# A change to a kernel

A Trainium2 kernel in raw Bass. Each change is traced through the code before it is run; then its result is given, and at the end why.

## The inputs

From the reference program:

~~~python
D_MODEL = 1024
BATCH = 1
SEQ = 2048
DEPTH = 2
DEC_BATCH = 1
DEC_SEQ = 64
PAST_LEN = 1024
CHUNK = 64
Q_BLOCK = 128
EPS = 1e-6
ROPE_BASE = 10000.0
MLA_HEADS = 8
QK_NOPE = 64
QK_ROPE = 32
V_HEAD = 64
Q_LORA = 384
KV_LORA = 256
M_HEADS = 4
M_DK = 64
M_DV = 128
G_HEADS = 8
G_DK = 128
G_DV = 128
CONV_W = 4
MIX_A = MLA_HEADS * V_HEAD + M_HEADS * M_DV
MIX_C = G_HEADS * G_DV
G_CONV_CH = 2 * G_HEADS * G_DK + G_HEADS * G_DV
IN_A_SIZES = (Q_LORA, KV_LORA, QK_ROPE, M_HEADS * M_DK, M_HEADS * M_DK, M_HEADS * M_DV,
              M_HEADS, M_HEADS, M_HEADS * M_DV, MIX_A)
IN_C_SIZES = (G_CONV_CH, G_HEADS, G_HEADS, MIX_C)
IN_A_DIM = sum(IN_A_SIZES)
IN_C_DIM = sum(IN_C_SIZES)
kernel_name = 'hybrid_mla_mlstm_gdn_stream_step'
~~~

## The kernel

This version passes the check below. Parts that the changes do not touch are left out, as marked.

~~~python
from contextlib import ExitStack
import concourse.bass as bass
from concourse import mybir
F32 = mybir.dt.float32
ALU = mybir.AluOpType
ACT = mybir.ActivationFunctionType
AXX = mybir.AxisListType.X
P = 128
D = 1024
SEQ = 2048
DEC = 64
PAST = 1024
KD = D // P
NT = SEQ // P
# ... lines 15 to 21 left out
GH, GD, GC = 8, 128, 3072
# ... lines 23 to 31 left out
class Chain:
    def __init__(self, eng, sem, per_round=0):
        self.eng, self.sem, self.n, self.base, self.k = eng, sem, per_round, 0, 0
    def round(self, t):
        assert self.k in (0, self.n), (self.k, self.n)
        self.base, self.k = t * self.n, 0
    def link(self, ins):
        self.k += 1
        ins.then_inc(self.sem, 1)
        self.eng.wait_ge(self.sem, self.base + self.k)
# ... lines 42 to 53 left out
        self.nc, self.K, self.layer = nc, K, layer
# ... lines 55 to 63 left out
    def load(self, sp, w, b):
        sp.dma_start(self.gate[:, :], b[2 * D:3 * D].partition_broadcast(2)).then_inc(self.bias_in, 16)
        for j in range(3):
            sp.dma_start(self.w[j][:, :, :], w[:, j * D:(j + 1) * D].rearrange("(k p) n -> p k n", p=P)).then_inc(self.w_in[j], 16)
# ... lines 68 to 88 left out
        nc, K, ch, mt = self.nc, self.K, Chain(dve, self.own), self.mt
# ... lines 90 to 104 left out
        ch.link(nc.vector.tensor_tensor(K["scale"][:, self.layer, :, :], mt[:, 8:16, :],
                                        K["cols"][:, g0:g0 + 8].unsqueeze(2).broadcast_to([P, 8, 2]), ALU.mult))
def setup(nc, io, sc, K):
    with ExitStack() as ctx:
        def sb(name, shape):
            return ctx.enter_context(nc.sbuf_tensor(name, shape, F32))
# ... lines 111 to 116 left out
        consts_in, vec_in, bcast_in, cols_done, cols_out, silu_t, silu_done, own, zeroed, zero_set, pad_stored = (
            nc.alloc_semaphore(f"p0_{n}") for n in
            ("consts_in", "vec_in", "bcast_in", "cols_done", "cols_out", "silu_t", "silu_done", "own", "zeroed",
             "zero_set", "pad_stored"))
# ... lines 121 to 185 left out
        for dst, c0 in ((wk, 0), (wv, DN)):
            sp.dma_start(dst[:, k, :].rearrange("p (h d) -> p h d", d=DN),
                         w[k * P:(k + 1) * P, :, c0:c0 + DN]).then_inc(loaded, 16)
def project_a(nc, io, sc, K):
    with ExitStack() as ctx:
        def sb(name, shape):
            return ctx.enter_context(nc.sbuf_tensor("a_" + name, shape, F32))
        def sem(name):
            return nc.alloc_semaphore("a_" + name)
# ... lines 195 to 201 left out
        junk = sb("junk", [P, D])
# ... lines 203 to 210 left out
        qT = sb("qT", [DQ, H, P])
        kT = sb("kT", [DQ, H, P])
# ... lines 213 to 216 left out
        pst = [ctx.enter_context(nc.psum_tensor(f"a_pst{i}", [P, 4, P], F32)) for i in range(2)]
# ... lines 218 to 232 left out
        act_own, dve_own = sem("act_own"), sem("dve_own")
# ... lines 234 to 298 left out
            def claim(name, t):
                b, c = slot(name, t)
                if later(c - 1):
                    pe.wait_ge(freed[b], c - 1)
                return bank[b], filled[b]
# ... lines 304 to 386 left out
            def take(name, t):
                b, c = slot(name, t)
                act.wait_ge(filled[b], c)
                return bank[b], freed[b]
# ... lines 391 to 455 left out
            def take(name, t):
                b, c = slot(name, t)
                dve.wait_ge(filled[b], c)
                return bank[b], freed[b]
# ... lines 460 to 529 left out
def project_past(nc, io, sc, K):
    with ExitStack() as ctx:
        def sb(name, shape):
            return ctx.enter_context(nc.sbuf_tensor("b_" + name, shape, F32))
        def sem(name):
            return nc.alloc_semaphore("b_" + name)
# ... lines 536 to 540 left out
        kT = sb("kT", [DQ, H, PAST])
        v = sb("v", [P, NP, H * DV])
        mod = Modulation(nc, ctx, K, "b_", 1)
        pst, psr, psv, psk = (ctx.enter_context(nc.psum_tensor(f"b_ps{i}", [P, 512], F32)) for i in range(4))
# ... lines 545 to 606 left out
def attend(nc, io, sc, K):
    with ExitStack() as ctx:
        def sb(name, shape):
            return ctx.enter_context(nc.sbuf_tensor("c_" + name, shape, F32))
        def sem(name):
            return nc.alloc_semaphore("c_" + name)
        HALF = 8
        kT = sb("kT", [DQ, H, SEQ + DEC])
# ... lines 615 to 620 left out
        sums = [sb(f"sums{u}", [P, H, 2]) for u in range(2)]
# ... lines 622 to 626 left out
        pst = [ctx.enter_context(nc.psum_tensor(f"c_pst{i}", [P, 4, P], F32)) for i in range(2)]
# ... lines 628 to 634 left out
        scored, expd, part_max, row_max, masked = (
            sem(n) for n in ("scored", "expd", "part_max", "row_max", "masked"))
# ... lines 637 to 644 left out
        tiles = {t: -(-keys[t] // P) for t in order}
# ... lines 646 to 728 left out
            def scores(s):
                t, h = head(s)
                n, k = rows(t), at(t)
                if t == TS:
                    pe.wait_ge(s_keys_in[h], 32)
                elif h == 0 and t % 4 == 0:
                    pe.wait_ge(keys_in[t // 4], 16)
                if h == 0:
                    pe.wait_ge(q_in[k % 2], 16 * (k // 2 + 1))
                for i in range(pieces[t]):
                    if before_at[s, i]:
                        pe.wait_ge(expd, before_at[s, i])
                    c0, c1 = i * HALF * P, min((i + 1) * HALF * P, keys[t])
                    for a in range(c0, c1, 512):
                        b = min(a + 512, c1)
                        o = place[s, i] * HALF * P + a - c0
                        mm = nc.tensor.matmul(ps[:n, o:o + b - a], q[k % 2][:, h, :n],
                                              kT[:, h, col0[t] + a:col0[t] + b], start=True, stop=True)
                    mm.then_inc(scored, 1)
# ... lines 748 to 888 left out
def mlstm(nc, io, sc, K):
    with ExitStack() as ctx:
        def sb(name, shape):
            return ctx.enter_context(nc.sbuf_tensor("m_" + name, shape, F32))
        def sem(name):
            return nc.alloc_semaphore("m_" + name)
        w_out = sb("w_out", [P, KD, D])
        gate = sb("gate", [P, 2, D])
        qk = [sb(f"qk{u}", [P, 512]) for u in range(2)]
# ... lines 898 to 913 left out
        sq = sb("sq", [P, MH, P])
        ex = [sb(f"ex{u}", [P, 16]) for u in range(2)]
        qT = sb("qT", [MK, MH, P])
        kT = sb("kT", [MK, MH, P])
# ... lines 918 to 937 left out
        ident, upto, after, negm, ones = (K["consts"][:, j, :] for j in (0, 1, 2, 4, 6))
# ... lines 939 to 949 left out
        def claim(pe, name, t):
            b, c = at(name, t)
            if later(c - 1):
                pe.wait_ge(freed[b], c - 1)
            return bank[b], filled[b]
        def take(eng, name, t):
            b, c = at(name, t)
            eng.wait_ge(filled[b], c)
            return bank[b], freed[b]
        def used(eng, name, t):
            b, c = at(name, t)
            eng.wait_ge(freed[b], c)
# ... lines 962 to 1139 left out
        def _(act):
# ... lines 1141 to 1144 left out
            def split_heads(dst, o, n, free, scale=1.0):
                nc.scalar.activation(dst[:, 0:MH:2, :n], by_head(o[0:MK, 0:2 * P], n), ACT.Copy, scale=scale)
                nc.scalar.activation(dst[:, 1:MH:2, :n], by_head(o[MK:P, 0:2 * P], n), ACT.Copy,
                                     scale=scale).then_inc(free, 1)
# ... lines 1149 to 1159 left out
            def body(t, u, i, nxt):
# ... lines 1161 to 1166 left out
                for h in range(MH):
                    ins = nc.scalar.activation(e[:n, h, :n], e[:n, h, :n], ACT.Exp, bias=g[u][:n, h:h + 1])
# ... lines 1169 to 1176 left out
        def _(dve):
# ... lines 1178 to 1209 left out
            def residual(t, u, half):
# ... lines 1211 to 1218 left out
                ins = nc.vector.tensor_tensor(xo[:n, c], xo[:n, c], x[u][:n, c], ALU.add)
# ... lines 1220 to 1289 left out
def project_c(nc, io, sc, K):
    with ExitStack() as ctx:
        def sb(name, shape):
            return ctx.enter_context(nc.sbuf_tensor("d_" + name, shape, F32))
        def sem(name):
            return nc.alloc_semaphore("d_" + name)
        NB = GC // P
        W = 4 * P
# ... lines 1298 to 1301 left out
        hT = [sb(f"hT{u}", [P, KD, W]) for u in range(2)]
        past = [sb(f"past{s}", [P, 3, NB]) for s in range(2)]
        prow = sb("prow", [3 * NB, P])
        xb = [sb(f"xb{u}", [P, 3 + W]) for u in range(2)]
# ... lines 1306 to 1312 stand in the diff
        pst = [ctx.enter_context(nc.psum_tensor(f"d_pst{i}", [P, 4, P], F32)) for i in range(2)]
        bank = [ctx.enter_context(nc.psum_tensor(f"d_bank{i}", [P, 512], F32)) for i in range(3)]
        tok = [ctx.enter_context(nc.psum_tensor(f"d_tok{i}", [P, 4, P], F32)) for i in range(2)]
        psc = ctx.enter_context(nc.psum_tensor("d_psc", [P, 512], F32))
        filled = [sem(f"filled{b}") for b in range(3)]
        freed = [sem(f"freed{b}") for b in range(3)]
        turned = [sem(f"turned{b}") for b in range(2)]
        turned_out = [sem(f"turned_out{b}") for b in range(2)]
# ... lines 1321 to 1326 stand in the diff
        tailT, tail_out, tail_stored = sem("tailT"), sem("tail_out"), sem("tail_stored")
        x_in = sem("x_in")
# ... lines 1329 to 1331 left out
        ident, ones = (K["consts"][:, CONST_NAMES.index(n), :] for n in ("ident", "ones"))
        parts = [(c, c + 4 * P) for c in range(0, GC, 4 * P)] + [(GC, W_C)]
        w_sem = [sem(f"w_in{j}") for j in range(len(parts))]
        ROUNDS = [[TS]] + [list(range(r, r + 4)) for r in range(0, NT, 4)]
# ... lines 1336 to 1342 left out
        work, late = [Item("norm", 0), Item("x", 0)], []
        def put_block(r, b):
            turn = Item("turn", r, b)
# ... lines 1346 to 1377 left out
        turns = [w for w in work if w.kind == "turn"]
        xs_items = [w for w in work if w.kind == "x"]
        norms = [w for w in work if w.kind == "norm"]
        zs = [w for w in work if w.kind == "z"]
        banked = [w for w in work if w.kind in ("block", "z", "ab")]
        for group in (blocks, turns, xs_items, norms, zs):
            for k, w in enumerate(group):
                w.k = k
        for k, w in enumerate(banked):
            w.bank, w.held = k % 3, k // 3 + 1
# ... lines 1388 to 1400 stand in the diff
        block = ctx.enter_context(nc.Block())
        @block.sync
        def _(sp):
            sp.dma_start(prow[:, :], io["state_gdn_conv"].rearrange("j (b p) -> (j b) p", p=P)).then_inc(past_in, 16)
            for j, (c0, c1) in enumerate(parts):
                if j >= 2:
                    sp.wait_ge(w_sem[j - 2], 16)
                sp.dma_start(w_in[:, :, c0:c1], io["c_w_in"][:, c0:c1].rearrange("(k p) n -> p k n", p=P)).then_inc(w_sem[j], 16)
# ... lines 1409 to 1419 left out
                    dst = sc["g_qT" if w.a < GH else "g_kT"][t0:t0 + w.tiles, :, w.a % GH, 0:w.n]
# ... lines 1421 to 1432 left out
        def _(pool):
# ... lines 1434 to 1440 left out
            for w in work:
# ... lines 1442 to 1448 left out
                elif w.kind == "block":
# ... lines 1450 to 1455 left out
                    nc.gpsimd.tensor_copy(xb[u][:, 0:3], ends).then_inc(headed, 1)
                    pool.wait_ge(freed[w.bank], w.held)
# ... lines 1458 to 1468 stand in the diff
            pe.wait_ge(past_in, 16)
            nc.tensor.transpose(psc[:, 0:3 * NB], prow[:, :], ident[0:3 * NB, 0:3 * NB]).then_inc(pastT, 1)
            for w in work:
                n = w.n
                if w.kind in ("block", "z", "ab"):
                    if w.r == 0:
                        pe.wait_ge(w_sem[w.a // 4 if w.kind == "block" else -1], 16)
# ... lines 1476 to 1493 left out
                elif w.kind in ("z", "ab"):
                    c0, width = (GC + 16 + w.b * 512, 512) if w.kind == "z" else (GC, 16)
                    for k in range(KD):
                        mm = nc.tensor.matmul(o[:n, 0:width], hT[w.r % 2][:, k, w.a * P:w.a * P + n],
                                              w_in[:, k, c0:c0 + width], start=(k == 0), stop=(k == KD - 1))
                    mm.then_inc(filled[w.bank], 1)
                elif w.kind == "turn":
                    if w.a >= GH:
                        u = w.v % 2
                        pe.wait_ge(silu_done, w.k + 1)
                        if w.v >= 2:
                            pe.wait_ge(turned_out[u], w.v // 2)
# ... lines 1506 to 1512 stand in the diff
                        else:
                            pe.wait_ge(past_set, 1)
                        if tails:
# ... lines 1516 to 1526 stand in the diff
                    if w.r > 0:
                        pe.wait_ge(tail_out, 1)
                    nc.tensor.transpose(psc[0:3 * NB, 0:P], past[SAMPLE if w.r == 0 else PROMPT][:, :, :].rearrange("p j b -> p (j b)"),
# ... lines 1530 to 1535 stand in the diff
                if w.kind == "norm":
# ... lines 1537 to 1539 left out
                    nc.scalar.activation(xn[:n, :], x[:n, :], ACT.Square, scale=float(D) ** -0.5,
                                         accum_out=xs[:n, 0:1]).then_inc(x_squared, 1)
                    act.wait_ge(x_squared, w.k + 1)
                elif w.kind == "x":
                    s = SAMPLE if w.r == 0 else PROMPT
                    for k in range(KD):
                        if k % 4 == 0:
                            act.wait_ge(xT_done, 2 * w.k + 1 + k // 4)
                        ins = nc.scalar.activation(hT[w.r % 2][:, k, w.a * P:w.a * P + n], pst[k // 4][:, k % 4, :n],
                                                   ACT.Identity, bias=K["shift"][:, 1, k, s:s + 1],
                                                   scale=K["scale"][:, 1, k, s:s + 1])
                        if k % 4 == 3:
                            ins.then_inc(hT_done, 1)
                elif w.kind == "block":
# ... lines 1554 to 1558 left out
                    nc.scalar.activation(xb[u][:, 3:3 + w.w], bank[w.bank][:, 0:w.w], ACT.Copy).then_inc(freed[w.bank], 1)
                    act.wait_ge(convolved, w.k + 1)
                    if w.k >= 1:
                        act.wait_ge(silu_done, w.k)
                    nc.scalar.activation(th[:, 0:w.w], cv[:, 0:w.w], ACT.Tanh).then_inc(tanhed, 1)
                elif w.kind == "z":
# ... lines 1565 to 1568 left out
                    nc.scalar.activation(tz[:n, :], bank[w.bank][:n, :], ACT.Tanh, scale=0.5).then_inc(z_tanh, 1)
# ... lines 1570 to 1575 stand in the diff
                elif w.kind == "tails":
# ... lines 1577 to 1580 left out
                    nc.scalar.activation(prow[:, :], psc[0:3 * NB, 0:P], ACT.Copy).then_inc(tail_out, 1)
# ... lines 1582 to 1586 left out
        def _(dve):
# ... lines 1588 to 1592 left out
            for w in work:
# ... lines 1594 to 1601 left out
                elif w.kind == "block":
# ... lines 1603 to 1609 left out
                    for j in range(1, CW):
                        ins = nc.vector.scalar_tensor_tensor(cv[:, 0:w.w], xb[u][:, j:j + w.w], tap[j],
                                                             cv[:, 0:w.w], ALU.mult, ALU.add)
                        if j < CW - 1:
                            ch.link(ins)
                    ins.then_inc(convolved, 1)
                    dve.wait_ge(tanhed, w.k + 1)
                    if w.k >= 2:
# ... lines 1618 to 1629 stand in the diff
                                          psc[:n, c0:c0 + 8 * m].rearrange("p (j e) -> p j e", e=8)[:, :, 0]).then_inc(sums_out, 1)
                elif w.kind == "z":
# ... lines 1632 to 1636 left out
                elif w.kind == "ab":
# ... lines 1638 to 1640 left out
def local(nc, io, sc, K):
    with ExitStack() as ctx:
        def sb(name, shape):
            return ctx.enter_context(nc.sbuf_tensor("l_" + name, shape, F32))
        def sem(name):
            return nc.alloc_semaphore("l_" + name)
        GR = range(2)
        LAG = 9
        NB = 4
# ... lines 1650 to 1664 stand in the diff
        prod = sb("prod", [P, 2048])
# ... lines 1666 to 1670 left out
        u16 = sb("u16", [P, NT + 1, 2 * GH])
# ... lines 1672 to 1692 stand in the diff
            a = i + LAG
            work += [("X32", i), ("E", a), ("TT32", i), ("KK0", a), ("X64", i), ("KK1", a), ("TT64", i), ("qk", a)]
# ... lines 1695 to 1701 stand in the diff
        def claim(pe, name, i):
            k = use[name, i]
            if k >= 8:
                pe.wait_ge(freed[k % 8], k // 8)
            return bank[k % 8], filled[k % 8]
        def done(eng, name, i):
            k = use[name, i]
            eng.wait_ge(filled[k % 8], k // 8 + 1)
        def take(eng, name, i):
            done(eng, name, i)
            return bank[use[name, i] % 8], freed[use[name, i] % 8]
        def used(eng, name, i):
            k = use[name, i]
            eng.wait_ge(freed[k % 8], k // 8 + 1)
        def heads(c):
            return slice(4 * c, 4 * c + 4)
        def view(o, m=P):
            return o[:, :].rearrange("p (h m) -> p h m", m=m)
# ... lines 1720 to 1722 left out
        block = ctx.enter_context(nc.Block())
# ... lines 1724 to 1741 stand in the diff
                b, j = IN_BATCH[i]
                if j == 0 and b >= 2:
                    sp.wait_ge(T_ready, b - 1)
                sp.wait_ge(st_D[i % 2], 64 * (i // 2 + 1))
                sp.dma_start(B[b % 2][j * 32:(j + 1) * 32, 0:SQ * SQ], sc["g_D"][TL[i]]).then_inc(B_in[b % 2], 16)
            def store_batch(b):
                n, m0 = 32 * len(BATCH[b]), 32 * BATCH[b][0]
                sp.wait_ge(T_ready, b + 1)
                sp.dma_start(sc["g_T"][m0:m0 + n, :], T[b % 2][:n, 0:SQ * SQ]).then_inc(st_T, 16)
                sp.wait_ge(TT_ready, b + 1)
                sp.dma_start(sc["g_TTd"][m0:m0 + n, :], TT[:n, :]).then_inc(st_TT, 16)
# ... lines 1753 to 1774 left out
            def next_levels(i):
# ... lines 1776 to 1779 left out
                        load_levels(x)
# ... lines 1781 to 1788 stand in the diff
                if a == 5:
# ... lines 1790 to 1796 stand in the diff
                    gather(a - 1)
                next_levels(i)
# ... lines 1799 to 1806 stand in the diff
                sp.wait_ge(st_D[u], 64 * n)
            for v in range(RING):
                sp.wait_ge(st_out[v], 32 * len(range(v, TILES, RING)))
        @block.tensor
        def _(pe):
            def products(name, i, left, right):
                o, fill = claim(pe, name, i)
                c = int(name[-1])
# ... lines 1815 to 1829 stand in the diff
                pe.wait_ge(lv_in[v], LV * (i // RING + 1))
                used(pe, "KK1", i)
# ... lines 1832 to 1835 left out
                mm.then_inc(fill, 1)
            def level32_out(i):
                v, x = i % RING, Xe[i % 2]
                o, fill = claim(pe, "TT32", i)
# ... lines 1840 to 1845 left out
                o, fill = claim(pe, "T10", i)
# ... lines 1847 to 1850 left out
            def level64(i):
                v = i % RING
                o, fill = claim(pe, "X64", i)
# ... lines 1854 to 1857 left out
                mm.then_inc(fill, 1)
            def level64_out(i):
                v = i % RING
                o, fill = claim(pe, "TT64", i)
                used(pe, "X64", i)
                used(pe, "TT32", i)
                for h in range(GH):
                    mm = nc.tensor.matmul(o[0:64, h * 64:(h + 1) * 64], X64[i % 2][64:128, h, :], TTo[v][64:128, h, 64:128],
                                          start=True, stop=True)
# ... lines 1867 to 1884 stand in the diff
                    level32_out(i)
                elif name == "X64":
# ... lines 1887 to 1890 left out
        def _(act):
            nc.scalar.activation(ea[:, :], K["a_log"], ACT.Exp).then_inc(par_a, 1)
            act.wait_ge(par_d, 1)
            nc.scalar.activation(soft[:, :, :], soft[:, :, :], ACT.Exp, scale=-1.0).then_inc(par_a, 1)
            act.wait_ge(par_a, 2)
            nc.scalar.activation(soft[:, :, :], soft[:, :, :], ACT.Ln, bias=1.0).then_inc(par_a, 1)
            nc.scalar.activation(lr[:, :, :], lr[:, :, :], ACT.Ln).then_inc(par_a, 1)
# ... lines 1898 to 1915 stand in the diff
                    done(act, "T10", i - 2)
                for r, q in PAIRS:
                    ins = nc.scalar.activation(Xe[i % 2][quarter(q), :, :], o[quarter(q), 0:GH * SQ].rearrange(
                        "p (h m) -> p h m", m=SQ), ACT.Copy)
                ins.then_inc(free, 1)
            def level32_out(i):
                o, free = take(act, "T10", i)
                nc.scalar.activation(Tc[i % RING][quarter(1), :, 0:SQ], o[quarter(1), 0:GH * SQ].rearrange(
                    "p (h m) -> p h m", m=SQ), ACT.Copy).then_inc(free, 1)
            def level64(i):
# ... lines 1926 to 1928 left out
                nc.scalar.activation(X64[i % 2][64:128, :, :], view(o, 64)[64:128], ACT.Copy).then_inc(free, 1)
# ... lines 1930 to 1941 stand in the diff
                if b >= 1:
                    act.wait_ge(st_TT, 16 * b)
                nc.scalar.activation(TT[:n, :].rearrange("p (s i) -> p s i", i=SQ),
                                     T[b % 2][:n, 0:SQ * SQ].rearrange("p (i s) -> p s i", s=SQ), ACT.Copy).then_inc(TT_ready, 1)
            for name, i in work:
                if name == "E":
# ... lines 1948 to 1955 stand in the diff
                    level32(i)
                elif name == "TT32":
                    level32_out(i)
                elif name == "X64":
                    level64(i)
                elif name == "TT64":
                    level64_out(i)
                    if i == 12:
# ... lines 1964 to 2005 stand in the diff
            NTH = [P, NT + 1, GH]
            ch.link(nc.vector.tensor_tensor(u16[:, :, 0:GH], K["abb"][:, :, 0:GH], K["dt_b"].unsqueeze(1).broadcast_to(NTH), ALU.add))
            ch.link(nc.vector.tensor_scalar(u16[:, :, GH:], K["abb"][:, :, GH:], -1.0, None, ALU.mult))
            ch.link(nc.vector.tensor_scalar(lr[:, :, :], K["ss"][:, :, GH:], EPS, None, ALU.add))
            nc.vector.scalar_tensor_tensor(soft[:, :, :], u16[:, :, :], -1.0, u16[:, :, :], ALU.mult, ALU.max).then_inc(par_d, 1)
            ch.link(nc.vector.tensor_scalar(K["eq"][:, :, :], K["ss"][:, :, 0:GH], EPS, EPS * GD, ALU.add, ALU.mult))
            dve.wait_ge(par_a, 4)
            ch.link(nc.vector.scalar_tensor_tensor(soft[:, :, :], u16[:, :, :], 0.0, soft[:, :, :], ALU.max, ALU.add))
            nc.vector.scalar_tensor_tensor(lb[:, :, :], soft[:, :, GH:], -1.0, lr[:, :, :], ALU.mult, ALU.subtract).then_inc(par_d, 1)
            ch.link(nc.vector.tensor_tensor(gg[:, :, :], soft[:, :, 0:GH], ea[:, :].unsqueeze(1).broadcast_to(NTH), ALU.mult))
# ... lines 2016 to 2034 stand in the diff
                for i in range(1, 8):
                    w = prod[:n, 0:4 * i * i].rearrange("p (q c j) -> p q c j", c=i, j=i)
                    inv.link(nc.vector.tensor_tensor(
                        w, Tq[:, :, 0:i, 0:i].rearrange("p q j c -> p q c j"),
                        Bq[:, :, 0:i, i].unsqueeze(2).broadcast_to([n, 4, i, i]), ALU.mult))
                    inv.link(nc.vector.tensor_reduce(Tq[:, :, i, 0:i], w, AXX, ALU.add))
            def at_block(a, n, r0, c0, rows_, cols_):
                return a[:n, 0:SQ * SQ].rearrange("p (s i) -> p s i", i=SQ)[:, r0:r0 + rows_, c0:c0 + cols_]
            def contract(n, out, left, right, i, c, j, last=None):
# ... lines 2044 to 2047 left out
                ins = nc.vector.tensor_reduce(out, w, AXX, ALU.add)
# ... lines 2049 to 2058 left out
            def blocks32(b, n, step):
# ... lines 2060 to 2064 left out
                else:
                    contract(n, at_block(T[b % 2], n, 16, 0, 8, 16), at_block(T[b % 2], n, 16, 16, 8, 8), x[:, 0:8, :], 8, 16, 8)
                    contract(n, at_block(T[b % 2], n, 24, 0, 8, 16), at_block(T[b % 2], n, 24, 16, 8, 16), x, 8, 16, 16, T_ready)
            def invert(b, step):
# ... lines 2069 to 2074 stand in the diff
                    blocks8(b, n)
                elif step == 1:
# ... lines 2077 to 2079 left out
            def level32_out(i):
                o, free = take(dve, "TT32", i)
                for r, q in PAIRS:
                    ins = nc.vector.tensor_copy(TTo[i % RING][quarter(r), :, quarter(q)],
                                                o[quarter(r), 0:GH * SQ].rearrange("p (h m) -> p h m", m=SQ))
                ins.then_inc(free, 1)
            def solve(a):
                b, step = (a - 1) // 4, (a - 1) % 4
                if 0 <= b < len(BATCH):
                    invert(b, step)
# ... lines 2090 to 2097 stand in the diff
                solve(a)
            for i in range(13, TILES):
                level32_out(i)
def recur(nc, io, sc, K):
    with ExitStack() as ctx:
        def sb(name, shape):
            return ctx.enter_context(nc.sbuf_tensor("r_" + name, shape, F32))
        def sem(name):
            return nc.alloc_semaphore("r_" + name)
        GR = range(2)
        TILES = NT + 1
# ... lines 2109 to 2111 left out
        kT, qT, TT, aT, z, ke, vb = ([sb(f"{n}{u}", [P, GH, P]) for u in range(2)]
# ... lines 2113 to 2115 left out
        S = [sb(f"S{s}", [P, GH, P]) for s in range(2)]
# ... lines 2117 to 2126 left out
        kT_in, qT_in, TT_in, aT_in, kv_in, z_in, x_in = (
            [sem(f"{n}_in{u}") for u in range(2)] for n in ("kT", "qT", "TT", "aT", "kv", "z", "x"))
# ... lines 2129 to 2134 left out
        sx, nk = K["sx"], K["nk"]
# ... lines 2136 to 2148 left out
        def claim(pe, name, t):
            b = BANK[name]
            if count[name, t] > 1:
                pe.wait_ge(freed[b], count[name, t] - 1)
            return bank[b], filled[b]
        def take(eng, name, t):
            done(eng, name, t)
            return bank[BANK[name]], freed[BANK[name]]
        def done(eng, name, t):
            eng.wait_ge(filled[BANK[name]], count[name, t])
        def used(eng, name, t):
            eng.wait_ge(freed[BANK[name]], count[name, t])
        def heads(c):
            return slice(4 * c, 4 * c + 4)
        def view(o):
            return o[:, :].rearrange("p (h m) -> p h m", m=P)
# ... lines 2165 to 2177 left out
        def _(sp):
# ... lines 2179 to 2239 left out
        def _(pe):
            def products(name, t, c, left, right):
                o, filled_ = claim(pe, f"{name}{c}", t)
                for h in range(4 * c, 4 * c + 4):
                    mm = nc.tensor.matmul(o[:, (h - 4 * c) * P:(h - 4 * c + 1) * P], left(h), right(h), start=True, stop=True)
                mm.then_inc(filled_, 1)
# ... lines 2246 to 2293 left out
        def _(act):
# ... lines 2295 to 2297 left out
            def square_x(t):
# ... lines 2299 to 2302 left out
                nc.scalar.activation(yo[:n, :], x[t % 2][:n, :], ACT.Square, scale=float(D) ** -0.5,
                                     accum_out=fs[:n, 0:1]).then_inc(x2_squared, 1)
            for t in range(TILES):
# ... lines 2306 to 2317 left out
                for h in range(GH):
                    sq = nc.scalar.activation(mix[:, h, :], o_sb[:, h, :], ACT.Square, accum_out=ms[:, h:h + 1])
# ... lines 2320 to 2455 left out
        sc = {"ym": scratch("ym", (T, S_W)), "v": scratch("v", (T, H * DV)), "kT": scratch("kT", (DQ, H, T)),
              "qT": scratch("qT", (DQ, H, T)), "pv": scratch("pv", (PAST, H * DV)),
              "pkT": scratch("pkT", (DQ, H, PAST)), "x1": scratch("x1", (T, D)),
              "mix": scratch("mix", (T, D)), "qkv": scratch("qkv", (SEQ + P, GC)), "z": scratch("z", (T, D)), "gate": scratch("gate", (2, 2, D)),
              "g_T": scratch("g_T", ((NT + 1) * 32, 1024)), "g_TTd": scratch("g_TTd", ((NT + 1) * 32, 1024))}
# ... lines 2461 to 2463 left out
        K = {}
# ... lines 2465 to 2512 left out
    for name, shape in OUTPUTS:
# ... lines 2514 to 2517 left out
~~~

## The check

Each version is built for the chip and then run in the instruction-level simulator with its race detector on. The run must end, and the outputs must be finite and agree with the reference within bounds. A version can fail by a data race, a semaphore race, a deadlock, NaN or inf, wrong values, a read of memory that it has not written, or a refusal by the build. The simulator fills memory that was never written with NaN and refuses most reads of bytes that still belong to an earlier tile.

## Change 1, to the kernel above

~~~diff
--- before.py
+++ after.py
@@ -1306,7 +1306,8 @@
         cv = sb("cv", [P, W])
         th = sb("th", [P, W])
         sl = [sb(f"sl{u}", [P, W]) for u in range(2)]
-        sq = sb("sq", [P, W])
+        sq = [sb(f"sq{u}", [P, W]) for u in range(2)]
+        junk = sb("junk", [P, P])
         ts = [sb(f"ts{u}", [P, 4, P]) for u in range(2)]
         tz = sb("tz", [P, 512])
         zo = sb("zo", [P, 512])
@@ -1321,6 +1322,7 @@
         (past_in, pastT, past_set, past_zero, wconv_half, x_squared, x_mean, x_rstd, x_scaled, xT_done, hT_done) = (
             sem(n) for n in ("past_in", "pastT", "past_set", "past_zero", "wconv_half", "x_squared", "x_mean", "x_rstd",
                              "x_scaled", "xT_done", "hT_done"))
+        act_own = sem("act_own")
         (headed, tailed, convolved, tanhed, silu_done, squared, summed, sums_out, z_tanh, own) = (
             sem(n) for n in ("headed", "tailed", "convolved", "tanhed", "silu_done", "squared", "summed", "sums_out",
                              "z_tanh", "own"))
@@ -1388,13 +1390,12 @@
         for w in blocks:
             w.turn = next(x for x in turns if x.block is w)
         wide = [w for w in turns if w.a < 2 * GH]
+        queries = [w for w in turns if w.a < GH]
         tokens = [w for w in turns if w.a >= GH]
-        for group, name in ((wide, "q"), (tokens, "v")):
-            for k, w in enumerate(group):
-                if name == "q":
-                    w.q = k
-                else:
-                    w.v = k
+        for k, w in enumerate(queries):
+            w.q = k
+        for k, w in enumerate(tokens):
+            w.v = k
         for w in wide:
             w.stored = sum(1 for y in wide if y.k % 2 == w.k % 2 and y.k <= w.k)
         rounds_x = {r: sum(len(ROUNDS[y]) for y in range(r + 1)) for r in range(len(ROUNDS))}
@@ -1458,11 +1459,6 @@
                     pool.wait_ge(headed, w.k + 1)
                     nc.gpsimd.tensor_copy(ends, xb[u][:, w.w:w.w + 3]).then_inc(tailed, 1)
                     pool.wait_ge(tailed, w.k + 1)
-                elif w.kind == "turn" and w.a < 2 * GH:
-                    pool.wait_ge(silu_done, w.k + 1)
-                    if w.q >= 1:
-                        pool.wait_ge(summed, w.q)
-                    nc.gpsimd.tensor_tensor(sq[:, 0:w.w], sl[w.k % 2][:, 0:w.w], sl[w.k % 2][:, 0:w.w], ALU.mult).then_inc(squared, 1)
         @block.tensor
         def _(pe):
             tails = 0
@@ -1506,7 +1502,7 @@
                         for j in range(w.tiles):
                             mm = nc.tensor.transpose(tok[u][:n, j, :], sl[w.k % 2][:, j * n:(j + 1) * n], ident)
                         mm.then_inc(turned[u], 1)
-                    if w.a < 2 * GH:
+                    if w.a < GH:
                         pe.wait_ge(squared, w.q + 1)
                         if w.q >= 1:
                             pe.wait_ge(sums_out, w.q)
@@ -1516,11 +1512,11 @@
                             pe.wait_ge(tail_out, tails)
                         c0 = 256 + w.q % 2 * 32
                         for j in range(w.tiles):
-                            mm = nc.tensor.matmul(psc[:n, c0 + 8 * j:c0 + 8 * j + 8], sq[:, j * n:(j + 1) * n], ones[:, 0:8],
+                            mm = nc.tensor.matmul(psc[:n, c0 + 8 * j:c0 + 8 * j + 8], sq[w.q % 2][:, j * n:(j + 1) * n], ones[:, 0:8],
                                                   start=True, stop=True)
                         mm.then_inc(summed, 1)
                 elif w.kind == "tails":
-                    summed_up = sum(1 for y in wide if work.index(y) < work.index(w))
+                    summed_up = sum(1 for y in queries if work.index(y) < work.index(w))
                     tails += 1
                     pe.wait_ge(sums_out, summed_up)
                     pe.wait_ge(tailed, 1 + max(b.k for b in blocks if (b.r == 0) == (w.r == 0)))
@@ -1530,6 +1526,7 @@
                                         ident).then_inc(tailT, 1)
         @block.scalar
         def _(act):
+            ch = Chain(act, act_own)
             tails = 0
             for w in work:
                 n = w.n
@@ -1570,6 +1567,10 @@
                 elif w.kind == "turn" and w.a >= GH:
                     u = w.v % 2
                     act.wait_ge(turned[u], w.v // 2 + 1)
+                    if w.a < 2 * GH:
+                        for j in range(w.tiles):
+                            t = ROUNDS[w.r][j]
+                            ch.link(nc.scalar.activation(junk[:n, :], tok[u][:n, j, :], ACT.Square, accum_out=K["ss"][:n, t, w.a:w.a + 1]))
                     if w.v >= 2:
                         act.wait_ge(st_t[u], 16 * (w.v // 2))
                     nc.scalar.activation(ts[u][:n, 0:w.tiles, :], tok[u][:n, 0:w.tiles, :], ACT.Copy).then_inc(turned_out[u], 1)
@@ -1618,12 +1619,19 @@
                         last = turns[w.k - 2]
                         if last.a >= GH:
                             dve.wait_ge(turned[last.v % 2], last.v // 2 + 1)
+                        if last.a < GH:
+                            dve.wait_ge(squared, last.q + 1)
                         if last.a < 2 * GH:
-                            dve.wait_ge(squared, last.q + 1)
                             dve.wait_ge(st_s[u], 16 * last.stored)
                     nc.vector.scalar_tensor_tensor(sl[u][:, 0:w.w], th[:, 0:w.w], 1.0, cv[:, 0:w.w],
                                                    ALU.add, ALU.mult).then_inc(silu_done, 1)
-                elif w.kind == "turn" and w.a < 2 * GH:
+                    if w.a < GH:
+                        q = w.turn.q
+                        dve.wait_ge(silu_done, w.k + 1)
+                        if q >= 2:
+                            dve.wait_ge(summed, q - 1)
+                        nc.vector.tensor_tensor(sq[q % 2][:, 0:w.w], sl[u][:, 0:w.w], sl[u][:, 0:w.w], ALU.mult).then_inc(squared, 1)
+                elif w.kind == "turn" and w.a < GH:
                     t0, m, c0 = ROUNDS[w.r][0], w.tiles, 256 + w.q % 2 * 32
                     dve.wait_ge(summed, w.q + 1)
                     nc.vector.tensor_copy(K["ss"][:n, t0:t0 + m, w.a],
@@ -1650,15 +1658,15 @@
         TILES = NT + 1
         RING = 4
         DEEP = LAG + 2
+        LOADS = 3
         TL = [TS] + list(range(NT))
         BATCH = [[0]] + [list(range(b, b + 4)) for b in range(1, TILES, 4)]
         IN_BATCH = {i: (b, j) for b, batch in enumerate(BATCH) for j, i in enumerate(batch)}
         SQ = 32
         FLAT = SQ * SQ + SQ
-        kT, qT, gm, M, aT = ([sb(f"{n}{u}", [P, GH, P]) for u in range(2)] for n in ("kT", "qT", "gm", "M", "aT"))
+        kT, qT = ([sb(f"{n}{v}", [P, GH, P]) for v in range(LOADS)] for n in ("kT", "qT"))
+        M, aT = ([sb(f"{n}{u}", [P, GH, P]) for u in range(2)] for n in ("M", "aT"))
         nA = [sb(f"nA{v}", [P, GH, P]) for v in range(DEEP)]
-        mu = sb("mu", [P, GH, P])
-        qs = sb("qs", [P, GH, P])
         B = [sb(f"B{u}", [P, FLAT]) for u in range(2)]
         T = [sb(f"T{u}", [P, FLAT]) for u in range(2)]
         TT = sb("TT", [P, SQ * SQ])
@@ -1672,21 +1680,22 @@
         soft = sb("soft", [P, NT + 1, 2 * GH])
         lr = sb("lr", [P, NT + 1, GH])
         lb = sb("lb", [P, NT + 1, GH])
+        Gc = sb("Gc", [P, NT + 1, GH])
         ea = sb("ea", [P, GH])
         bank = [ctx.enter_context(nc.psum_tensor(f"l_bank{i}", [P, 512], F32)) for i in range(8)]
         filled = [sem(f"filled{b}") for b in range(8)]
         freed = [sem(f"freed{b}") for b in range(8)]
         par_d, par_a, own, inv_own, cleared = (sem(n) for n in ("par_d", "par_a", "own", "inv_own", "cleared"))
-        kT_in, qT_in, st_aT, st_D, B_in = ([sem(f"{n}{u}") for u in range(2)] for n in ("kT_in", "qT_in", "st_aT", "st_D", "B_in"))
-        gm_ready, mu_ready, aT_ready, T_ready, TT_ready, st_T, st_TT = (
-            sem(n) for n in ("gm_ready", "mu_ready", "aT_ready", "T_ready", "TT_ready", "st_T", "st_TT"))
+        kT_in, qT_in = ([sem(f"{n}_in{v}") for v in range(LOADS)] for n in ("kT", "qT"))
+        st_aT, st_D, B_in = ([sem(f"{n}{u}") for u in range(2)] for n in ("st_aT", "st_D", "B_in"))
+        decayed, masked, T_ready, TT_ready, st_T, st_TT = (sem(n) for n in ("decayed", "masked", "T_ready", "TT_ready", "st_T", "st_TT"))
         lv_in = [sem(f"lv_in{v}") for v in range(RING)]
         st_out = [sem(f"st_out{v}") for v in range(RING)]
         LV = 16 * 7
         const = {name: K["consts"][:, j, :] for j, name in enumerate(CONST_NAMES)}
         ident = const["ident"]
         gg, sx = K["gg"], K["sx"]
-        work = []
+        work = [("sums", 0)]
         for a in range(LAG):
             work += [("E", a), ("KK0", a), ("KK1", a), ("qk", a)]
         for i in range(TILES - LAG):
@@ -1695,7 +1704,7 @@
         tail = list(range(TILES - LAG, TILES))
         for g in (tail[0:1], tail[1:3], tail[3:5], tail[5:7], tail[7:9]):
             work += [(n, i) for n in ("X32", "TT32", "X64", "TT64") for i in g]
-        BANKS = {"E": ("E0", "E1", "small"), "KK0": ("KK0",), "KK1": ("KK1",),
+        BANKS = {"sums": ("sums",), "E": ("E0", "E1"), "KK0": ("KK0",), "KK1": ("KK1",),
                  "qk": ("qk0", "qk1"), "X32": ("X32",), "TT32": ("TT32", "T10"), "X64": ("X64",), "TT64": ("TT64",)}
         order = [(name, i) for w, i in work for name in BANKS[w]]
         use = {key: k for k, key in enumerate(order)}
@@ -1724,18 +1733,18 @@
         @block.sync
         def _(sp):
             def load(i):
-                u, t = i % 2, TL[i]
-                if i >= 2:
-                    done(sp, "qk1", i - 2)
-                sp.dma_start(kT[u][:, :, :], sc["g_kT"][t]).then_inc(kT_in[u], 16)
-                sp.dma_start(qT[u][:, :, :], sc["g_qT"][t]).then_inc(qT_in[u], 16)
+                v, t = i % LOADS, TL[i]
+                if i >= LOADS:
+                    done(sp, "qk1", i - LOADS)
+                sp.dma_start(kT[v][:, :, :], sc["g_kT"][t]).then_inc(kT_in[v], 16)
+                sp.dma_start(qT[v][:, :, :], sc["g_qT"][t]).then_inc(qT_in[v], 16)
             def store_products(i):
                 u, t = i % 2, TL[i]
                 used(sp, "KK1", i)
                 for r in range(NB):
                     sp.dma_start(sc["g_D"][t][r * GH:(r + 1) * GH, :].rearrange("h (s i) -> s h i", i=SQ),
                                  nA[i % DEEP][quarter(r), :, quarter(r)]).then_inc(st_D[u], 16)
-                sp.wait_ge(aT_ready, 2 * i + 2)
+                used(sp, "qk1", i)
                 sp.dma_start(sc["g_aT"][t][0:64], aT[u][0:64, :, :]).then_inc(st_aT[u], 16)
                 sp.dma_start(sc["g_aT"][t][64:128, :, 64:128], aT[u][64:128, :, 64:128]).then_inc(st_aT[u], 16)
             def gather(i):
@@ -1781,8 +1790,8 @@
                 elif j == 0:
                     for x in BATCH[b][2:4]:
                         load_levels(x)
-            load(0)
-            load(1)
+            for i in range(LOADS):
+                load(i)
             for a in range(LAG):
                 if a >= 1:
                     gather(a - 1)
@@ -1790,7 +1799,7 @@
                     store_batch(0)
                     load_levels(0)
                 store_products(a)
-                load(a + 2)
+                load(a + LOADS)
             for i in range(TILES):
                 a = i + LAG
                 if a - 1 < TILES:
@@ -1799,8 +1808,8 @@
                 store_levels(i)
                 if a < TILES:
                     store_products(a)
-                if a + 2 < TILES:
-                    load(a + 2)
+                if a + LOADS < TILES:
+                    load(a + LOADS)
             for u in range(2):
                 n = (TILES + 1 - u) // 2
                 sp.wait_ge(st_aT[u], 32 * n)
@@ -1815,15 +1824,20 @@
                 for h in range(4):
                     mm = nc.tensor.matmul(o[:, h * P:(h + 1) * P], left[:, 4 * c + h, :], right[:, 4 * c + h, :], start=True, stop=True)
                 mm.then_inc(fill, 1)
+            def sums():
+                o, fill = claim(pe, "sums", 0)
+                n = (NT + 1) * GH
+                for j, name in enumerate(("upto", "after", "ones")):
+                    mm = nc.tensor.matmul(o[:, j * n:(j + 1) * n], const[name], gg[:, :, :].rearrange("p t h -> p (t h)"),
+                                          start=True, stop=True)
+                mm.then_inc(fill, 1)
             def decays(i):
                 for c in GR:
                     o, fill = claim(pe, f"E{c}", i)
-                    pe.wait_ge(gm_ready, 2 * i + c + 1)
-                    nc.tensor.matmul(view(o), const["after"], gm[i % 2][:, heads(c), :], start=True, stop=True).then_inc(fill, 1)
-                o, fill = claim(pe, "small", i)
-                for j, name in enumerate(("upto", "after", "ones")):
-                    mm = nc.tensor.matmul(o[:, j * GH:(j + 1) * GH], const[name], gg[:, TL[i], :], start=True, stop=True)
-                mm.then_inc(fill, 1)
+                    for h in range(4):
+                        g = gg[:, TL[i], 4 * c + h:4 * c + h + 1]
+                        mm = nc.tensor.matmul(o[:, h * P:(h + 1) * P], g.broadcast_to([P, P]), const["upto"], start=True, stop=True)
+                    mm.then_inc(fill, 1)
             def level32(i):
                 v = i % RING
                 o, fill = claim(pe, "X32", i)
@@ -1867,18 +1881,20 @@
                 mm.then_inc(fill, 1)
             pe.wait_ge(par_d, 3)
             for name, i in work:
-                u = i % 2
-                if name == "E":
+                v = i % LOADS
+                if name == "sums":
+                    sums()
+                elif name == "E":
                     decays(i)
                 elif name == "KK0":
-                    pe.wait_ge(kT_in[u], 16 * (i // 2 + 1))
-                    products("KK0", i, kT[u], kT[u])
+                    pe.wait_ge(kT_in[v], 16 * (i // LOADS + 1))
+                    products("KK0", i, kT[v], kT[v])
                 elif name == "KK1":
-                    products("KK1", i, kT[u], kT[u])
+                    products("KK1", i, kT[v], kT[v])
                 elif name == "qk":
-                    pe.wait_ge(qT_in[u], 16 * (i // 2 + 1))
-                    products("qk0", i, kT[u], qT[u])
-                    products("qk1", i, kT[u], qT[u])
+                    pe.wait_ge(qT_in[v], 16 * (i // LOADS + 1))
+                    products("qk0", i, kT[v], qT[v])
+                    products("qk1", i, kT[v], qT[v])
                 elif name == "X32":
                     level32(i)
                 elif name == "TT32":
@@ -1898,18 +1914,27 @@
             act.wait_ge(par_d, 2)
             nc.scalar.activation(K["nk"][:, :, :], lr[:, :, :], ACT.Exp, scale=0.5).then_inc(par_a, 1)
             nc.scalar.activation(K["bk"][:, :, :], lb[:, :, :], ACT.Exp).then_inc(par_a, 1)
+            act.wait_ge(par_d, 4)
+            n = (NT + 1) * GH
+            o, free = take(act, "sums", 0)
+            nc.scalar.activation(sx[:, :, :, :].rearrange("p t j h -> p j t h"),
+                                 o[:, 0:3 * n].rearrange("p (j t h) -> p j t h", j=3, h=GH), ACT.Exp).then_inc(free, 1)
             def decays(i):
                 for c in GR:
                     o, free = take(act, f"E{c}", i)
                     if i >= 2:
                         used(act, f"KK{c}", i - 2)
-                        act.wait_ge(mu_ready, 2 * (i - 2) + c + 1)
+                        used(act, f"qk{c}", i - 2)
                     for h in range(4):
-                        ins = nc.scalar.activation(M[i % 2][:, 4 * c + h, :], o[:, h * P:(h + 1) * P], ACT.Exp,
-                                                   bias=lb[:, TL[i], 4 * c + h:4 * c + h + 1])
+                        ins = nc.scalar.activation(M[i % 2][:, 4 * c + h, :], o[:, h * P:(h + 1) * P], ACT.Relu, scale=-1.0,
+                                                   bias=Gc[:, TL[i], 4 * c + h:4 * c + h + 1])
                     ins.then_inc(free, 1)
-                o, free = take(act, "small", i)
-                nc.scalar.activation(sx[:, TL[i], :, :], o[:, 0:3 * GH].rearrange("p (j h) -> p j h", h=GH), ACT.Exp).then_inc(free, 1)
+                for c in GR:
+                    used(act, f"E{c}", i)
+                    for h in range(4 * c, 4 * c + 4):
+                        ins = nc.scalar.activation(M[i % 2][:, h, :], M[i % 2][:, h, :], ACT.Exp, scale=-1.0,
+                                                   bias=lb[:, TL[i], h:h + 1])
+                    ins.then_inc(decayed, 1)
             def level32(i):
                 o, free = take(act, "X32", i)
                 if i >= 2:
@@ -1930,12 +1955,6 @@
             def level64_out(i):
                 o, free = take(act, "TT64", i)
                 nc.scalar.activation(TTo[i % RING][0:64, :, 64:128], view(o, 64)[0:64], ACT.Copy).then_inc(free, 1)
-            def scores(i):
-                for c in GR:
-                    o, free = take(act, f"qk{c}", i)
-                    if i >= 1:
-                        act.wait_ge(aT_ready, 2 * (i - 1) + c + 1)
-                    nc.scalar.activation(qs[:, heads(c), :], view(o), ACT.Copy).then_inc(free, 1)
             def turned_batch(b):
                 n = 32 * len(BATCH[b])
                 act.wait_ge(T_ready, b + 1)
@@ -1948,8 +1967,6 @@
                     decays(i)
                     if i == 5:
                         turned_batch(0)
-                elif name == "qk":
-                    scores(i)
                 elif name == "X32":
                     if i in (0, 4, 8):
                         turned_batch(i // 4 + 1)
@@ -1964,42 +1981,16 @@
                         turned_batch(4)
         @block.gpsimd
         def _(pool):
-            def over_rows(a, m=P):
-                return a.unsqueeze(2).broadcast_to([a.shape[0], a.shape[1], m])
-            def over_heads(name, m=4):
-                return const[name].unsqueeze(1).broadcast_to([P, m, P])
-            def sources(i):
-                for c in GR:
-                    if i >= 2:
-                        done(pool, f"E{c}", i - 2)
-                    nc.gpsimd.tensor_tensor(gm[i % 2][:, heads(c), :], over_rows(gg[:, TL[i], heads(c)]), over_heads("upto"),
-                                            ALU.mult).then_inc(gm_ready, 1)
             def masks(i):
                 for c in GR:
-                    used(pool, f"E{c}", i)
-                    if i >= 1:
-                        pool.wait_ge(aT_ready, 2 * (i - 1) + c + 1)
-                    nc.gpsimd.tensor_tensor(mu[:, heads(c), :], M[i % 2][:, heads(c), :], over_heads("upto"),
-                                            ALU.mult).then_inc(mu_ready, 1)
-            def scores(i):
-                u = i % 2
-                for c in GR:
-                    used(pool, f"qk{c}", i)
-                    pool.wait_ge(mu_ready, 2 * i + c + 1)
-                    if c == 0 and i >= 2:
-                        pool.wait_ge(st_aT[u], 32 * (i // 2))
-                    nc.gpsimd.tensor_tensor(aT[u][:, heads(c), :], qs[:, heads(c), :], mu[:, heads(c), :],
-                                            ALU.mult).then_inc(aT_ready, 1)
+                    pool.wait_ge(decayed, 2 * i + c + 1)
+                    m = M[i % 2][:, heads(c), :]
+                    nc.gpsimd.affine_select(m, m, [[0, 4], [1, P]], ALU.is_ge, 0.0, base=0, channel_multiplier=-1).then_inc(masked, 1)
             for v in range(RING):
                 nc.gpsimd.memset(TTo[v][:, :, :], 0.0).then_inc(cleared, 1)
                 nc.gpsimd.memset(Tc[v][:, :, :], 0.0).then_inc(cleared, 1)
-            pool.wait_ge(par_d, 3)
-            sources(0)
             for a in range(TILES):
-                if a + 1 < TILES:
-                    sources(a + 1)
                 masks(a)
-                scores(a)
         @block.vector
         def _(dve):
             ch = Chain(dve, own)
@@ -2016,19 +2007,28 @@
             ch.link(nc.vector.tensor_scalar(gg[:, :, :], gg[:, :, :], -1.0, None, ALU.mult))
             nc.vector.memset(gg[DEC:P, TS, :], 0.0).then_inc(par_d, 1)
             dve.wait_ge(par_d, 3)
+            o, _ = take(dve, "sums", 0)
+            nc.vector.tensor_copy(Gc[:, :, :], o[:, 0:(NT + 1) * GH].rearrange("p (t h) -> p t h", h=GH)).then_inc(par_d, 1)
             for u in range(2):
                 ch.link(nc.vector.memset(T[u][:, :], 0.0))
                 ch.link(nc.vector.memset(T[u][:, 0:SQ * SQ + SQ].rearrange("p (s i) -> p s i", i=SQ + 1)[:, :, 0:1], 1.0))
             inv = Chain(dve, inv_own)
-            def decayed(i):
+            def key_scores(i):
                 for c in GR:
                     o, free = take(dve, f"KK{c}", i)
-                    used(dve, f"E{c}", i)
+                    dve.wait_ge(masked, 2 * i + c + 1)
                     if c == 0 and i >= DEEP:
                         done(dve, "X64", i - DEEP)
                         dve.wait_ge(st_D[(i - DEEP) % 2], 64 * ((i - DEEP) // 2 + 1))
                     nc.vector.scalar_tensor_tensor(nA[i % DEEP][:, heads(c), :], view(o), -1.0, M[i % 2][:, heads(c), :],
                                                    ALU.mult, ALU.mult).then_inc(free, 1)
+            def attended(i):
+                u = i % 2
+                for c in GR:
+                    o, free = take(dve, f"qk{c}", i)
+                    if c == 0 and i >= 2:
+                        dve.wait_ge(st_aT[u], 32 * (i // 2))
+                    nc.vector.tensor_tensor(aT[u][:, heads(c), :], view(o), M[u][:, heads(c), :], ALU.mult).then_inc(free, 1)
             def blocks8(b, n):
                 Bq = B[b % 2][:n, :].rearrange("p (q r) -> p q r", r=264)[:, :, 0:256].rearrange("p q (j c) -> p q j c", c=SQ)
                 Tq = T[b % 2][:n, :].rearrange("p (q r) -> p q r", r=264)[:, :, 0:256].rearrange("p q (j c) -> p q j c", c=SQ)
@@ -2069,6 +2069,8 @@
                 n = 32 * len(BATCH[b])
                 if step == 0:
                     dve.wait_ge(B_in[b % 2], 16 * sum(len(BATCH[x]) for x in range(b % 2, b + 1, 2)))
+                    if b >= 1:
+                        dve.wait_ge(T_ready, b)
                     if b >= 2:
                         dve.wait_ge(st_T, 16 * (b - 1))
                         dve.wait_ge(TT_ready, b - 1)
@@ -2090,8 +2092,9 @@
             for a in range(TILES):
                 if a >= LAG:
                     level32_out(a - LAG)
+                key_scores(a)
+                attended(a)
                 solve(a)
-                decayed(a)
             for a, levels in ((17, (8, 9, 10)), (18, (11, 12)), (19, ()), (20, ())):
                 for i in levels:
                     level32_out(i)
~~~

### Trace

1. Hunks in order.
- project_c buffers: `sq` becomes two buffers, with new `junk` [P,P] and `act_own`.
- Indices: `queries` (a<GH) are numbered q; `tokens` keep v.
- Pool loses the squaring of `sl`.
- PE: the sum matmul runs for queries only, from `sq[w.q % 2]`; the tails count uses `queries`.
- ACT: keys get Square with `accum_out=K["ss"]` from `tok[u]`.
- DVE: `sq` is made after silu, for queries; the copy to `K["ss"]` is for queries.
- local buffers: three `kT`/`qT`; `gm`, `mu`, `qs` go; `Gc` is new.
- local names: semaphores `decayed` and `masked`, work item `sums`, and no `small` bank.
- SP: loads by LOADS=3; the aT store waits `used(qk1)`.
- PE: `sums()`, and E from broadcast `g` against `upto`.
- ACT: sx at once; Relu then Exp into M; `scores` goes.
- Pool: per tile only `affine_select` on M.
- DVE: Gc copy, `key_scores`, `attended`, a wait on T_ready, and solve moved last.

2. Does the double `sq` get overwritten early? DVE writes `sq[q%2]` after `wait_ge(summed, q - 1)`. For q=2 that is summed>=1, so PE has finished turn 0, the last reader of slot 0. For q=3 it is 2. PE reads after `squared >= q+1`. Both directions are covered. The DVE read of `sl[u]` follows `wait_ge(silu_done, w.k + 1)`, its own completion.

3. Removed Pool waits: silu_done and summed. `sl[u]` reuse at block k looks at turns[k-2]: a query waits squared and `st_s`, a key waits `turned` (condition a>=GH) and `st_s`, a value waits `turned`. Every reader of `sl` is named: DVE squaring, PE transpose, SP store.

4. Can DVE stall at block q on summed q-1? PE turn q-2 needs sums_out>=q-2, which DVE gives at turn q-3. The code that places turns in `work` is left out. With turns trailing their blocks by one or two, turn q-3 precedes block q in the DVE list, so no cycle is visible.

5. Key sums. `tok[u][:n, j, :]` holds tokens on partitions and 128 channels free, so a row square sum is what the ones matmul gave. The destination is `K["ss"][:n, t, w.a:w.a+1]`, with t=`ROUNDS[w.r][j]`: TS for round 0 with n=64, else r..r+3. DVE fills columns below 8, ACT columns 8..15, all disjoint. ACT reads PSUM after `turned`, and PE rewrites only after `turned_out`, incremented by the later Copy. `junk` rewrites are separated by `ch.link`; with per_round 0 the count simply rises, one wait per increment.

6. The tails count: sums_out is now incremented per query, and `queries` before the tails item is exactly that number. Numbers agree with `pe.wait_ge(sums_out, w.q)`.

7. Space. project_c grows 2048+512 bytes per partition. Visible parts: w_in 4112*8*4=131584, hT 32768, past 576, prow 512, xb 4120, cv and th 4096, sl 4096, sq 4096, junk 512, ts 4096, tz and zo 4096, totalling 190552. x and xn add about 8192. The constants K are left out, so the total cannot be formed; about 14 KB remains for them under 208 KiB. local shrinks: 16 KiB go, 8 KiB come, plus Gc of 544 bytes.

8. The `sums` bank. n=17*8=136, 3n=408 fp32, within one 512 bank. Order: sums k=0, E0 1, E1 2, KK0 3, KK1 4, qk0 5, qk1 6, next E0 7, next E1 8 on bank 0. DVE reads bank 0 and raises par_d to 4 (earlier 1, 2, 3). ACT does `wait_ge(par_d, 4)` before its read, so the collision the Trainium skill's PSUM page describes between two readers of one bank does not arise. Bank 0 is freed by ACT after both, and claim k=8 waits freed[0]>=1. Does an early PE start lack data? PE waits par_d 3, after gg is negated and cleared.

9. Three or four matmuls with start=True share a bank. Each clears bits only, writes its own columns and accumulates nothing, so the PSUM page's rule on open groups is not hit.

10. Values of E. Stationary `g` broadcast has lhsT[k,m]=g[k]; out[m,i]=sum g[k]*upto[k,i]=G_i. Gc[j]=sum upto[k,j]*g[k]=G_j. Relu(-E+Gc)=G_j-G_i for i>=j, nonnegative as g<=0. Exp(-that+lb) equals the former exp(G_i-G_j+lb). For i<j it is finite, exp(lb). Cancellation costs some fp32 bits, small unless G is huge. The broadcast operand keeps dim 0 as partitions and a free step of 0; the Trainium skill gives no prohibition, and the access form itself is expressible as step/count.

11. The mask: value = base - p + i, kept where >=0, so i>=p, filled with 0.0 otherwise. That is `upto`, inclusive diagonal. The head step is 0, matching [P,4,P]. nA now also sees the mask, but its lower part came from exp(lb) and carried no meaning; `Bq[:, :, 0:i, i]` reads rows above the diagonal. Pool touches SBUF only.

12. M ordering. ACT decays(i): for i>=2 `used(KK c, i-2)` and `used(qk c, i-2)`, both DVE increments, cover the DVE readers. DVE itself waited `masked`, so Pool is covered too. The in-place Exp waits `used(act, E c, i)`, the last of four Relus on a strict FIFO engine. Exp increments `decayed` 2i+c+1, Pool waits that, then `masked` 2i+c+1, and DVE key_scores waits it for c=0,1. attended(i) follows on DVE, past both waits.

13. aT. DVE writes slot u after `st_aT[u] >= 32*(i//2)`: i=2 needs 32, the two stores of tile 0; i=16 needs 256, eight tiles. SP stores after `used(qk1)`; the qk0 product is earlier on the same in-order DVE.

14. Loads. load(3) waits qk1 0 filled; KK0, KK1 and qk0 precede on PE, which completes in order. PE waits kT_in[v]>=16*(i//3+1): tile 3 needs 32, tile 16 needs 96 on v=1 (tiles 1,4,7,10,13,16: six). Loop one loads 3..11, loop two 12..16. No tile is missed.

15. Deadlock in the steady state. Eleven banks per trip: X32,E0,E1,TT32,T10,KK0,X64,KK1,TT64,qk0,qk1. Eight back: X32 on previous TT32, E0 on T10, E1 on KK0(a-1), TT32 on X64, T10 on KK1(a-1), KK0 on TT64, X64 on qk0(a-1), KK1 on qk1(a-1), TT64 on X32(i), qk on E(a). DVE frees TT32, KK and qk of trip a-1 before level32_out at trip a, and X32, T10, X64, TT64 and E(a) are freed by ACT. No cycle.

16. Solve after the products. ACT turned_batch(1) before decays(9) needs T_ready 2, from solve(8), whose products need only E(8). turned_batch(2) before E(13) needs solve(12). solve(5) needs gather(4), made by SP after store_products(4), which needs attended(4), already past. T_ready>=b at step 0 is DVE's own finished batch: b=1 needs 1, from solve(4). `next_levels` is left out in part, yet SP's changed product wait is met before solve(a), so it does not depend on that solve.

17. Weighing. No fault was found. The riskiest access is M, written by ACT twice, by Pool in place, and read by DVE; it is closed by `used(act, f"qk{c}", i - 2)` and `dve.wait_ge(masked, 2 * i + c + 1)`. Residual risk lies in project_c space and the unseen order of turns. The forecast is a pass.

Verdict before the run: it passes the check (chance of passing: 83 in 100).

### Result

The version passed the check. It also gave the right result on a Trainium2 chip.

## Why change 1 passed

A near version failed with a data race:

~~~text
RaceCondition: Single-core race (core 0)
WRITE(l_prod) without proper synchronization with prior op READ(l_prod) which is DVE instruction #2570, but this WRITE is only synchronized with DVE instructions through #2569.
Prior Instruction I-20955 : DVE TensorReduce wait:S[l_inv_own]>=29 out=[dt.float32@l_T0_set+768:[[1056, 32], [32, 8], [1, 16]]] in=[dt.float32@l_prod_set:[[2048, 32], [16, 128], [1, 16]]] op=AluOpType.add axis=AxisListType.X  update:S[l_T_ready]++1
[cut]
~~~

From that version to this one:

~~~diff
--- before.py
+++ after.py
@@ -2070,4 +2070,6 @@
                 if step == 0:
                     dve.wait_ge(B_in[b % 2], 16 * sum(len(BATCH[x]) for x in range(b % 2, b + 1, 2)))
+                    if b >= 1:
+                        dve.wait_ge(T_ready, b)
                     if b >= 2:
                         dve.wait_ge(st_T, 16 * (b - 1))
~~~

The easiest place to break was `prod`, the scratch that every inversion step on DVE shares. The last reduce of a batch increments `T_ready` and has no `inv.link`, so its read of `prod` needs another wait before the next batch writes there.

Before the change `solve(a)` stood ahead of `decayed(a)`. The final reduce of batch 0, in `solve(4)`, preceded the DVE products of tile 4. SP waited `used(sp, "KK1", i)`, stored to `g_D` and gathered tile 4, and `solve(5)` waited on `B_in`. A completion later than the reduce thus reached DVE through SP.

Now `key_scores(4)` and `attended(4)` come before `solve(4)`. The same `B_in` wait proves only work ahead of the reduce. The waits under `b >= 2` concern batch b-2. `dve.wait_ge(T_ready, b)` restores the order: value 1 for batch 1, from that very reduce.

The near version lacks only this wait and the `if b >= 1:` above it. Its message names a TensorReduce on 32 partitions, out `l_T0`, update `l_T_ready`: the last reduce of batch 0, the only 32-partition batch. The conflicting write is likely the first product of batch 1. The deciding rule comes from the message, for DVE instructions such as these two: a write must be synchronized with the prior read, even on one engine. The near version on a chip: not run.

The trace in hindsight. The forecast was right. Step 16 came nearest: it saw that solve now follows the products and that `T_ready` for b=1 is 1, from `solve(4)`. It used the line only to rule out a stall and never asked what it orders. Neither the reuse of `prod` nor the lost path through `KK1`, SP and `B_in` appears, so the real risk was left unexamined.



Step 4 rested on the left-out placement of turns, and step 7 on the unprinted size of K. The pass settles both, as it does the legality of the broadcast stationary operand in step 10 and the precision there within the bounds.

To carry over. When a block of work on one engine is moved past instructions whose completions travel through other queues and come back as a wait, check which scratch reuse that round trip was ordering, above all where the last instruction of a chain increments another semaphore instead of its own link.
